# A change to a kernel

A Trainium2 kernel in Tile. Each change is traced through the code before it is run; then its result is given, and at the end why.

## The inputs

From the reference program:

~~~python
D_MODEL = 2048
BATCH = 1
SEQ = 128
DEPTH = 1
DEC_BATCH = 1
DEC_SEQ = 256
PAST_LEN = 128
GRID_W = 64
MLSTM_WIDTH = D_MODEL // 2
N_HEADS = 8
HEAD_DIM = MLSTM_WIDTH // N_HEADS
POOL_WIDTH = D_MODEL - MLSTM_WIDTH
POOL_WINDOWS = (2, 4, 8, 16)
N_POOL_GROUPS = len(POOL_WINDOWS)
POOL_GROUP_DIM = POOL_WIDTH // N_POOL_GROUPS
N_GATES = 4
PROJ_WIDTH = 4 * MLSTM_WIDTH + N_GATES * N_HEADS + POOL_WIDTH
D_FF = 4 * D_MODEL
CHUNK = 128
N_MOD = 6
EPS = 1e-6
kernel_name = "hymba_mlstm_pool_flow_step"
_drawn_inputs = setup_inputs
def setup_inputs(seed: int = 0) -> dict:
    key = jax.random.key(seed)
    ks = jax.random.split(key, 20)
    nrm = jax.random.normal
    f32 = jnp.float32
    x_prompt = nrm(ks[0], (BATCH, SEQ, D_MODEL), f32)
    x_sample = nrm(ks[1], (DEC_BATCH, DEC_SEQ, D_MODEL), f32)
    c = nrm(ks[2], (DEC_BATCH, D_MODEL), f32)
    state_C = 0.5 * nrm(ks[3], (DEC_BATCH, DEPTH, 2, N_HEADS, HEAD_DIM, HEAD_DIM), f32)
    state_n = 0.5 * nrm(ks[4], (DEC_BATCH, DEPTH, 2, N_HEADS, HEAD_DIM), f32)
    state_m = 0.5 * nrm(ks[5], (DEC_BATCH, DEPTH, 2, N_HEADS), f32)
    c_ctx = nrm(ks[6], (D_MODEL,), f32)
    w_in = nrm(ks[7], (DEPTH, D_MODEL, PROJ_WIDTH), f32) * D_MODEL ** -0.5
    ib = 0.1 * nrm(ks[8], (DEPTH, 2, N_HEADS), f32)
    fb = jnp.linspace(3.0, 6.0, N_HEADS, dtype=f32) + 0.1 * nrm(ks[9], (DEPTH, 2, N_HEADS), f32)
    gate_bias = jnp.stack([ib[:, 0], fb[:, 0], ib[:, 1], fb[:, 1]], axis=1)
    mlstm_norm_w = 1.0 + 0.1 * nrm(ks[10], (DEPTH, MLSTM_WIDTH), f32)
    pool_w = nrm(ks[11], (DEPTH, N_POOL_GROUPS, POOL_GROUP_DIM, POOL_GROUP_DIM), f32) * POOL_GROUP_DIM ** -0.5
    pool_scale = 1.0 + 0.1 * nrm(ks[12], (DEPTH, POOL_WIDTH), f32)
    w_out = nrm(ks[13], (DEPTH, MLSTM_WIDTH + POOL_WIDTH, D_MODEL), f32) * (MLSTM_WIDTH + POOL_WIDTH) ** -0.5
    ada_w = nrm(ks[14], (DEPTH, D_MODEL, N_MOD * D_MODEL), f32) * (0.5 * D_MODEL ** -0.5)
    ada_b = 0.02 * nrm(ks[15], (DEPTH, N_MOD * D_MODEL), f32)
    norm_w = 1.0 + 0.1 * nrm(ks[16], (DEPTH, 4, D_MODEL), f32)
    w1 = nrm(ks[17], (DEPTH, D_MODEL, D_FF), f32) * D_MODEL ** -0.5
    w2 = nrm(ks[18], (DEPTH, D_FF, D_MODEL), f32) * D_FF ** -0.5
    return {"x_prompt": x_prompt, "x_sample": x_sample, "c": c,
            "state_C": state_C, "state_n": state_n, "state_m": state_m,
            "c_ctx": c_ctx, "w_in": w_in, "gate_bias": gate_bias, "mlstm_norm_w": mlstm_norm_w,
            "pool_w": pool_w, "pool_scale": pool_scale, "w_out": w_out,
            "ada_w": ada_w, "ada_b": ada_b, "norm_w": norm_w, "w1": w1, "w2": w2}
def setup_inputs(seed=0):
    import zlib
    import numpy as np
    out = dict(_drawn_inputs(seed))
    spreads = {}
    factors = {'state_C': 5.431, 'state_n': 8.0, 'state_m': 8.0, 'mlstm_norm_w': 3.875}
    for name, (base, spread) in spreads.items():
        noise = np.random.default_rng([zlib.crc32(name.encode()), seed]).standard_normal(out[name].shape)
        drawn = base * np.exp(spread * noise) if base else spread * noise
        out[name] = __import__('jax').numpy.asarray(drawn.astype(out[name].dtype))
    for name, factor in factors.items():
        out[name] = (out[name] * factor).astype(out[name].dtype)
    return out
~~~

## The kernel

This version passes the check below. Parts that the changes do not touch are left out, as marked.

~~~python
from contextlib import ExitStack
import concourse.bass as bass
import concourse.tile as tile
from concourse import mybir
from concourse._compat import with_exitstack
F32 = mybir.dt.float32
F32R = mybir.dt.float32r
AF = mybir.ActivationFunctionType
ALU = mybir.AluOpType
AX = mybir.AxisListType
P = 128
D = 2048
KT = D // P
NTOK = 384
NH = 8
M = 1024
DFF = 8192
EPS = 1e-6
WINDOWS = (2, 4, 8, 16)
GROUPS = ((0, 128), (128, 384))
C_ID, C_ONE, C_SEL, C_U, C_NU, C_L, C_NL, C_PC, C_PL = 0, 1, 2, 3, 4, 5, 6, 7, 11
N_CST = 15
N_SLOT = 55
N_W = 4
N_ADA = 4
N_E = 1
ADA_STEPS = (0, 4, 4, 0, 0)
X_ORDER = "aaabaaaaaa"
N_X = 4
RATE_GF = 0.4
RATE_GS = 0.25
S_FIRST, S_LAST, N_LAST = 1, 6, 2
LAG = 4
N_AHEAD = 3
RATES = (1.5, 1.3, 1.3)
GATE_AT = 1, 6, 10
@with_exitstack
def hymba_kernel(
    ctx: ExitStack,
    tc: tile.TileContext,
    x_prompt, x_sample, c, state_C, state_n, state_m, c_ctx, w_in, gate_bias, mlstm_norm_w,
    pool_w, pool_scale, w_out, ada_w, ada_b, norm_w, w1, w2, consts,
    y_prompt, y_sample, new_C, new_n, new_m,
):
    nc = tc.nc
    w_in, w_out, w1, w2, ada_w = w_in[0], w_out[0], w1[0], w2[0], ada_w[0]
    const = ctx.enter_context(tc.tile_pool(name="const", bufs=1))
    wp = ctx.enter_context(tc.tile_pool(name="wp", bufs=3))
    slots = ctx.enter_context(tc.tile_pool(name="slots", bufs=N_SLOT))
    ada_scope = ExitStack()
    adap = ada_scope.enter_context(tc.tile_pool(name="adap", bufs=1, side="right"))
    psum = ctx.enter_context(tc.tile_pool(name="psum", bufs=8, space=bass.MemoryType.PSUM))
    dram = ctx.enter_context(tc.tile_pool(name="dram", bufs=1, space=bass.MemoryType.DRAM))
    def slot(name, dt=F32):
        return slots.tile([P, 386], dt, tag="t", name=name)
    def bank(name):
        return psum.tile([P, 512], F32, tag="ps", name=name)
    cst = const.tile([P, 3, P], F32, name="cst")
# ... lines 59 to 61 left out
    cc = const.tile([P, 2, 16], F32, name="cc")
    vp_scope, pre_scope = ExitStack(), ExitStack()
    vp = vp_scope.enter_context(tc.tile_pool(name="vp", bufs=1))
    pre = pre_scope.enter_context(tc.tile_pool(name="pre", bufs=1))
    prm = pre.tile([P, 2, P], F32, name="prm")
    masks = vp.tile([P, N_CST - 3, P], F32, name="masks")
    nc.scalar.dma_start(cst[:, 0:3], cs_src[:, 0:3])
    vsb = [vp.tile([P, NH, 129], F32, name=f"v{i}") for i in range(3)]
    gsb = vp.tile([P, 3, 32], F32, name="gsb")
    x_tok = [pre.tile([P, D], F32, tag=f"x{i}", name=f"xtok{i}") for i in range(3)]
    nc.sync.dma_start(x_tok[0], x_prompt[0])
    nc.sync.dma_start(cc[:, 0, :], c_ctx.rearrange("(p j) -> p j", j=16))
    nc.sync.dma_start(cc[:, 1, :], c[0].rearrange("(p j) -> p j", j=16))
    for i in (1, 2):
        nc.sync.dma_start(x_tok[i], x_sample[0, (i - 1) * P:i * P])
    nc.gpsimd.dma_start(prm[0:96, 1, :], ada_b[0].rearrange("(r p) -> r p", p=P))
    nc.gpsimd.dma_start(prm[0:64, 0, :], norm_w[0].rearrange("i (k p) -> (i k) p", p=P))
    nc.gpsimd.dma_start(prm[64:72, 0, :], mlstm_norm_w[0].rearrange("(k p) -> k p", p=P))
    nc.gpsimd.dma_start(prm[72:80, 0, :], pool_scale[0].rearrange("(k p) -> k p", p=P))
    gbias = const.tile([P, 32], F32, name="gbias")
    nc.gpsimd.dma_start(gbias, gate_bias[0].rearrange("g h -> (g h)").partition_broadcast(P))
    mprev = const.tile([40, 3], F32, name="mprev")
# ... lines 84 to 86 left out
    mhalf = const.tile([P, 8], F32, name="mhalf")
# ... lines 88 to 90 left out
    cT = adap.tile([P, 16, 38], F32, name="cT")
    nc.vector.memset(cT, 0.0)
    sg = const.tile([P, 2, 16], F32, name="sg")
# ... lines 94 to 98 left out
    prmT = const.tile([P, 176], F32, name="prmT")
# ... lines 100 to 103 left out
    def load_w(pieces, name, n=1024, after=(), later=None):
        raw = wp.tile([P, 1024], F32, tag="raw", name=f"raw_{name}", bufs=3)
        a = pieces[0][1].shape[1]
        rv = raw[:, 0:n].rearrange("p (a b) -> p a b", a=a)
        for off, src in pieces:
            load_w.ins = nc.sync.dma_start(rv[:, :, off:off + src.shape[2]], src).ins
        hi = wp.tile([P, 1024], F32R, tag="hi", name=f"hi_{name}", bufs=N_W)
        lo = wp.tile([P, 1024], F32R, tag="lo", name=f"lo_{name}", bufs=N_W)
        with ExitStack() as es:
            for ins in after:
                es.enter_context(tc.issue_after(ins))
            nc.scalar.activation(hi[:, 0:n], raw[:, 0:n], AF.Copy)
            low = lambda: nc.vector.tensor_tensor(lo[:, 0:n], raw[:, 0:n], hi[:, 0:n].bitcast(F32), op=ALU.subtract)
            if later is None:
                low()
            else:
                later.append(low)
        return (hi[:, 0:n].rearrange("p (a b) -> p a b", a=a), lo[:, 0:n].rearrange("p (a b) -> p a b", a=a))
    def mm3(ps, lh, ll, rh, rl, start, stop):
        nc.tensor.matmul(ps, lh, rh, start=start, stop=False)
        nc.tensor.matmul(ps, lh, rl, start=False, stop=False)
        mm3.ins = nc.tensor.matmul(ps, ll, rh, start=False, stop=stop).ins
    def wview(w):
        return w.rearrange("(k p) n -> p k n", p=P)
    class Feed:
        def __init__(self, gen, rate):
            self.gen, self.rate, self.due = gen, rate, 0.0
        def __call__(self):
            self.due += self.rate
            while self.due >= 1.0:
                self.due -= 1.0
                next(self.gen, None)
        def finish(self):
            for _ in self.gen:
                pass
    steps_done = []
    def gemm_T(w, cols, xs, n, evac, feeds=(), korder=(0, 1, 2, 3), name="g", hold=None):
        wv = wview(w)
        acc = {}
        for g, c0 in enumerate(cols):
            for o in range(2):
                acc[g, o] = bank(f"acc_{name}_{c0}_{o}")
        beside = hold or (lambda ki, g: steps_done[-LAG] if len(steps_done) >= LAG else ())
        for ki, kc in enumerate(korder):
            for g, c0 in enumerate(cols):
                hi, lo = load_w([(0, wv[:, 4 * kc:4 * kc + 4, c0:c0 + 256])], f"{name}_{c0}_{kc}", after=beside(ki, g))
                for k in range(4):
                    xh, xl = xs(4 * kc + k)
                    for o in range(2):
                        mm3(acc[g, o][:, 0:n], hi[:, k, o * P:(o + 1) * P], lo[:, k, o * P:(o + 1) * P],
                            xh[:, 0:n], xl[:, 0:n], ki == 0 and k == 0, ki == 3 and k == 3)
                steps_done.append([])
                for f in feeds:
                    f()
        for g, c0 in enumerate(cols):
            for o in range(2):
                evac(c0 // P + o, acc[g, o])
    def split_T(src, name, n=NTOK):
        hi, lo = slot(f"{name}h", F32R), slot(f"{name}l", F32R)
        nc.scalar.activation(hi[:, 0:n], src, AF.Copy)
        nc.vector.tensor_tensor(lo[:, 0:n], src, hi[:, 0:n].bitcast(F32), op=ALU.subtract)
        return hi, lo
    def rstd_cols(out, ss, n, scale):
        nc.vector.tensor_scalar(out, ss, scale, EPS, op0=ALU.mult, op1=ALU.add)
        nc.gpsimd.tensor_tensor(out, out, mhalf[:, 0:n], op=ALU.pow)
    def bcast_row(col, name, ps=None):
        dg = slot(f"dg_{name}")
        dgv = dg[:, 0:NTOK].rearrange("p (i t) -> p i t", t=P)
        nc.vector.tensor_tensor(dgv, ident.unsqueeze(1).to_broadcast([P, 3, P]), col.unsqueeze(2).to_broadcast([P, 3, P]), op=ALU.mult)
        ps = bank(f"bc_{name}") if ps is None else ps
        nc.tensor.matmul(ps[:, 0:NTOK], ones, dg[:, 0:NTOK], start=True, stop=True)
        return ps
    mod = const.tile([P, 6, KT, 2], F32, name="mod")
    aw = ada_w.rearrange("(p j) n -> p j n", j=16)
    def ada_gate(parts, raws):
        n = len(parts)
        ps = bank("ada_gate")
        for b, (i, k0, _) in enumerate(parts):
            j0 = 0
            while j0 < 16:
                run = []
                for raw in raws:
                    m = min(raw.shape[1], 16 - j0)
                    if m > 0:
                        nc.sync.dma_start(raw[:, 0:m], aw[:, j0:j0 + m, i * D + k0 * P:i * D + k0 * P + 512])
                        run += [(j0 + a, raw[:, a, :]) for a in range(m)]
                        j0 += m
                yield
                for j, slab in run:
                    g = j % 4
                    nc.tensor.matmul(ps[32 * g:32 * g + 32], cT[:, j, 6 - 2 * b:38 - 2 * b], slab,
                                     start=b == 0 and j < 4, stop=b == n - 1 and j >= 12)
                if b < n - 1 or j0 < 16:
                    yield
        yield from ada_rows(parts, ps)
    def ada_mat(parts, tags=("ada",), raws=None):
        n, nk = len(parts), parts[0][2]
        w, nj = nk * P, 8 // nk
        ps = bank(f"ada_{parts[0][0]}_{parts[0][1]}")
        for b, (i, k0, _) in enumerate(parts):
            c0 = i * D + k0 * P
            for j0 in range(0, 16, nj):
                tag = tags[b % len(tags)]
                raw = raws.pop(0) if raws else None
                if raw is None:
                    raw = (wp if tag == "lo" else adap).tile([P, nj, w], F32, tag=tag, name=f"ada_raw_{i}_{k0}_{j0}", bufs=N_W if tag == "lo" else N_ADA)
                    nc.sync.dma_start(raw, aw[:, j0:j0 + nj, c0:c0 + w])
                for a in range(nj):
                    j = j0 + a
                    g = j % 4
                    nc.tensor.matmul(ps[32 * g:32 * g + 32, 0:w], cT[:, j, 6 - 2 * b:38 - 2 * b], raw[:, a, :],
                                     start=b == 0 and j < 4, stop=b == n - 1 and j >= 12)
                if b < n - 1 or j0 + nj < 16:
                    yield
        yield from ada_rows(parts, ps)
    def ada_rows(parts, ps):
        n, nk = len(parts), parts[0][2]
        w = nk * P
        sb = adap.tile([P, 512], F32, tag="adasb", name=f"ada_sb_{parts[0][0]}_{parts[0][1]}", bufs=1)
        with tc.high_priority():
            nc.scalar.activation(sb[:, 0:w], ps[:, 0:w], AF.Copy)
        yield
        at = 256 if w <= 256 else 0
        for k in range(nk):
            nc.tensor.matmul(ps[:, at + 8 * k:at + 8 * k + 2 * n], sb[:, k * P:(k + 1) * P], cst[:, C_SEL, 0:2 * n], start=True, stop=True)
        for b, (i, k0, _) in enumerate(parts):
            ada_finish(i, k0, nk, ps[:, at:at + 8 * nk].rearrange("p (k r) -> p k r", r=8)[:, :, 2 * b:2 * b + 2])
        yield
    def ada_finish(i, k0, nk, ps):
        v = mod[:, i, k0:k0 + nk, :]
        nc.vector.tensor_tensor(
            v, ps,
            abias[:, i, k0:k0 + nk].unsqueeze(2).to_broadcast([P, nk, 2]), op=ALU.add)
        if i in (1, 4):
            w = nw[:, i // 2, k0:k0 + nk].unsqueeze(2).to_broadcast([P, nk, 2])
            nc.vector.scalar_tensor_tensor(v, v, 1.0, w, op0=ALU.add, op1=ALU.mult)
        elif i in (2, 5):
            w = nw[:, 1 if i == 2 else 3, k0:k0 + nk].unsqueeze(2).to_broadcast([P, nk, 2])
            nc.vector.tensor_tensor(v, v, w, op=ALU.mult)
    vec = {}
    def ada_vec(i, c, n):
        acc = vec["acc"].tile([P, 2, n], F32, tag="adaacc", name=f"ada_acc_{i}_{c}", bufs=1)
        c0, nj = i * D + c, vec["slab"] // n
        def load(t):
            raw = vec["pool"].tile([P, nj, n], F32, tag="ada", name=f"ada_raw_{i}_{c}_{t}", bufs=vec["bufs"])
            nc.sync.dma_start(raw, aw[:, nj * t:nj * t + nj, c0:c0 + n])
            return raw
        beside = vec.get("beside", {})
        raw = load(0)
        yield
        for t in range(16 // nj):
            if t in beside:
                next(beside[t], None)
            ahead = load(t + 1) if t < 16 // nj - 1 else None
            for a in range(nj):
                for g in range(2):
                    cj = sg[:, g, nj * t + a:nj * t + a + 1]
                    if t == 0 and a == 0:
                        nc.vector.tensor_scalar(acc[:, g, :], raw[:, a, :], cj, None, op0=ALU.mult)
                    else:
                        nc.vector.scalar_tensor_tensor(acc[:, g, :], raw[:, a, :], cj, acc[:, g, :], op0=ALU.mult, op1=ALU.add)
            raw = ahead
            if ahead is not None:
                yield
        yield
        w = n // 2
        nk = w // P
        if "end" in beside:
            next(beside["end"], None)
        ps = bank(f"adav_{i}_{c}")
        for h in range(2):
            for g in range(2):
                r = 32 * (2 * h + g)
                nc.tensor.matmul(ps[r:r + 32, 0:w], ones[:, 0:32], acc[:, g, h * w:(h + 1) * w], start=True, stop=True)
        sb = vec["pool"].tile([P, 512], F32, tag="adasb", name=f"adav_sb_{i}_{c}", bufs=1)
        nc.scalar.activation(sb[:, 0:w], ps[:, 0:w], AF.Copy)
        yield
        pf = bank(f"adaf_{i}_{c}")
        for k in range(nk):
            nc.tensor.matmul(pf[:, 4 * k:4 + 4 * k], sb[:, k * P:(k + 1) * P], ident[:, 0:P:32], start=True, stop=True)
        for h in range(2):
            ada_finish(i, c // P + nk * h, nk, pf[:, 0:4 * nk].rearrange("p (k r) -> p k r", r=4)[:, :, 2 * h:2 * h + 2])
        yield
    ksteps = [(k, 2) for k in range(0, KT, 2)]
    NS = len(ksteps)
    def first_ada():
        for k0, nk in ksteps:
            if k0 == 0:
                yield from ada_mat([(1, k0, nk)])
                yield from ada_mat([(0, k0, nk)], ("lo",))
            elif k0 == 2:
                yield from ada_mat([(0, k0, nk), (1, k0, nk)])
            else:
                yield from ada_eight(k0)
    def ada_eight(k0):
        ps = bank(f"ada_{k0}")
        raws = []
        for m in (3, 3, 2):
            for _ in range(m):
                i, j0 = divmod(4 * len(raws), 16)
                raw = (spare.pop(0) if len(raws) < 4 else
                       adap.tile([P, 4, 256], F32, tag="ada", name=f"ada_raw_{i}_{k0}_{j0}", bufs=N_ADA))
                if len(raws) < 4:
                    spare.append(raw)
                nc.sync.dma_start(raw, aw[:, j0:j0 + 4, i * D + k0 * P:i * D + k0 * P + 256])
                raws.append(raw)
            if m == 3:
                yield
        for b, i in enumerate((0, 1)):
            for j in range(16):
                g = j % 4
                nc.tensor.matmul(ps[32 * g:32 * g + 32, 0:256], cT[:, j, 6 - 2 * b:38 - 2 * b], raws[4 * i + j // 4][:, j % 4, :],
                                 start=b == 0 and j < 4, stop=b == 1 and j >= 12)
        yield from ada_rows([(0, k0, 2), (1, k0, 2)], ps)
    ada0 = first_ada()
    ssq = const.tile([P, 3, 2], F32, name="ssq")
    junk = wp.tile([P, 1024], F32, tag="hi", name="junk", bufs=N_W)
    rx = const.tile([P, 3], F32, name="rx")
    ss = const.tile([P, 3], F32, name="ss")
    xT_dram = dram.tile([P, KT, NTOK], F32, name="xT_dram")
    xT = [slot(f"xT{k}") for k in range(KT)]
    rbc = pre.tile([P, NTOK], F32, name="rbc")
    def squares(i):
        for q in range(2):
            nc.scalar.activation(junk, x_tok[i][:, q * 1024:(q + 1) * 1024], AF.Square, accum_out=ssq[:, i, q:q + 1])
    def transpose_x(i, k0, on_act):
        ps = bank(f"xt_{i}_{k0}")
        for a in range(4):
            nc.tensor.transpose(ps[:, a * P:(a + 1) * P], x_tok[i][:, (k0 + a) * P:(k0 + a + 1) * P], ident)
        for a in range(4):
            dst, src = xT[k0 + a][:, i * P:(i + 1) * P], ps[:, a * P:(a + 1) * P]
            if on_act:
                nc.scalar.activation(dst, src, AF.Copy)
            else:
                nc.vector.tensor_copy(dst, src)
    squares(0)
    for q in range(4):
        transpose_x(0, 4 * q, q == 3)
    pp = bank("pp")
    nc.tensor.transpose(pp[:, 0:96], prm[0:96, 1, :], ident[0:96, 0:96])
    nc.tensor.transpose(pp[:, 96:176], prm[0:80, 0, :], ident[0:80, 0:80])
    nc.vector.tensor_copy(prmT[:, 80:176], pp[:, 0:96])
    nc.vector.tensor_copy(prmT[:, 0:80], pp[:, 96:176])
    squares(1)
    for q in range(4):
        transpose_x(1, 4 * q, False)
    squares(2)
    for q in range(4):
        if q == 2:
            nc.vector.tensor_reduce(ss, ssq, axis=AX.X, op=ALU.add)
            rstd_cols(rx, ss, 3, 1.0 / D)
        transpose_x(2, 4 * q, q >= 2)
    for op in X_ORDER:
        if op == "a":
            next(ada0)
        else:
            nc.vector.tensor_copy(rbc, bcast_row(rx, "rx")[:, 0:NTOK])
    h = []
    wv_in = wview(w_in)
    U0, V0 = 4 * M + 32, 2 * M
    u_sb = [pre.tile([P, D], F32, tag=f"x{i}", name=f"u{i}") for i in range(3)]
    spare = [t.rearrange("p (j c) -> p j c", c=256) for t in (*(t[:, M:] for t in u_sb), masks[:, 0:8].rearrange("p n q -> p (n q)"))]
    for i in range(3):
        nc.gpsimd.memset(vsb[i][:, :, 128:129], 1.0)
    chunks = [("u", 0, 512), ("u", 512, 512), ("v", 0, 3), ("v", 3, 3), ("v", 6, 2)]
    def make_h(s, between=None):
        ts = []
        for k in range(ksteps[s][0], sum(ksteps[s])):
            t, hi, lo = slot(f"hm{k}"), slot(f"hh{k}", F32R), slot(f"hl{k}", F32R)
            ts.append((k, t, hi, lo))
            for g, (a, b) in enumerate(GROUPS):
                nc.vector.scalar_tensor_tensor(t[:, a:b], xT[k][:, a:b], mod[:, 1, k, g:g + 1], rbc[:, a:b], op0=ALU.mult, op1=ALU.mult)
        if between is not None:
            between()
        for k, t, hi, lo in ts:
            for g, (a, b) in enumerate(GROUPS):
                i1 = nc.scalar.activation(hi[:, a:b], t[:, a:b], AF.Identity, bias=mod[:, 0, k, g:g + 1])
                i2 = nc.vector.scalar_tensor_tensor(lo[:, a:b], t[:, a:b], mod[:, 0, k, g:g + 1], hi[:, a:b].bitcast(F32), op0=ALU.add, op1=ALU.subtract)
            h.append((hi, lo))
        return i1.ins, i2.ins
    def load_chunk(s, ci, after=(), later=None):
        kind, c0, w = chunks[ci]
        ks = slice(ksteps[s][0], sum(ksteps[s]))
        if kind == "u":
            n, pieces = w, [(0, wv_in[:, ks, U0 + c0:U0 + c0 + w])]
        else:
            n, pieces = w * P, [(0, wv_in[:, ks, V0 + c0 * P:V0 + (c0 + w) * P])]
            if c0 == 6:
                pieces.append((n, wv_in[:, ks, 4 * M:4 * M + 32]))
                n += 32
        return load_w(pieces, f"{kind}_{c0}_{s}", ksteps[s][1] * n, after, later) + (n,)
    lo_later = []
    loaded = {0: load_chunk(0, 0, later=lo_later)}
    def load_ahead(m, n):
        for q in range(m, min(m + n, NS * len(chunks))):
            if q not in loaded:
                s, ci = divmod(q, len(chunks))
                loaded[q] = load_chunk(s, ci, h_ins if s == 0 else ())
                if q == NS * len(chunks) - 1:
                    with tc.issue_after(load_w.ins):
                        nc.sync.dma_start(masks, cs_src[:, 3:N_CST])
    h_ins = make_h(0, lambda: next(ada0))
    lo_later[0]()
    order.close()
    order2 = ExitStack()
    order2.enter_context(tc.manual_schedule(engines={mybir.EngineType.PE}))
    for s in range(NS):
        for ci, (kind, c0, w) in enumerate(chunks):
            k0, nk = ksteps[s]
            load_ahead(5 * s + ci, 1 if s == 0 and ci < 2 else N_AHEAD)
            hi, lo, n = loaded.pop(5 * s + ci)
            acc = [bank(f"{kind}_{c0}_{s}_{i}") for i in range(3)]
            ways = ((0, 0), (1, 0), (0, 1))
            for ps in [ways[n:n + 1] for n in range(3)] if s == ci == 0 else [ways]:
                for k in range(nk):
                    for i in range(3):
                        for a, b in ps:
                            nc.tensor.matmul(acc[i][:, 0:n], h[k0 + k][a][:, i * P:(i + 1) * P], (hi, lo)[b][:, k, :],
                                             start=k == 0 and a + b == 0, stop=k == nk - 1 and b == 1)
                    if ci == 3 and k == 0:
                        next(ada0, None)
            if s == ci == 0:
                load_ahead(1, 1)
            for _ in range((ADA_STEPS if s == 0 else (1, 1, 1, 0, 0))[ci]):
                next(ada0, None)
            if ci == 3 and s < NS - 1:
                make_h(s + 1)
            for i in range(3):
                if kind == "u":
                    dst, src = u_sb[i][:, c0:c0 + w], acc[i][:, 0:n]
                else:
                    dst, src = vsb[i][:, c0:c0 + w, 0:128], acc[i][:, 0:w * P].rearrange("p (h e) -> p h e", e=P)
                if s == 0:
                    nc.scalar.activation(dst, src, AF.Copy)
                else:
                    nc.vector.tensor_tensor(dst, src, dst, op=ALU.add)
                if kind == "v" and c0 == 6:
                    nc.vector.tensor_tensor(gsb[:, i, :], acc[i][:, w * P:n], gbias if s == 0 else gsb[:, i, :], op=ALU.add)
    order2.close()
    hx = lambda k: h[k]
    mix = [None] * KT
    def pooling():
        for gi in range(4):
            ph = []
            for ct in range(2):
                ps = bank(f"pool_{gi}_{ct}")
                for i in range(3):
                    c0 = gi * 256 + ct * P
                    nc.tensor.matmul(ps[:, i * P:(i + 1) * P], u_sb[i][:, c0:c0 + P], masks[:, (C_PC if i == 0 else C_PL) + gi - 3, :], start=True, stop=True)
                ph.append(split_T(ps[:, 0:NTOK], f"p{gi}{ct}"))
            hi, lo = load_w([(0, pool_w[0, gi].rearrange("(k p) n -> p k n", p=P))], f"pw{gi}", n=512)
            yield
            for dt_ in range(2):
# ... lines 457 to 461 left out
                t = slot(f"mixp{ch}")
                nc.scalar.activation(t[:, 0:NTOK], ps[:, 0:NTOK], AF.Copy, scale=psc[:, ch:ch + 1])
                mix[8 + ch] = t
            yield
    tokc = ((0, 1, 2), (0, 2, 1))
    last = (127, 0)
    acol = vp.tile([P, 3, 2, 8], F32, name="acol")
    ecol = vp.tile([P, 3, 8, 2], F32, name="ecol")
    gcol = vp.tile([P, 3, 2, 8], F32, name="gcol")
    glast = vp.tile([P, 40], F32, name="glast")
    nT = vp.tile([P, 16], F32, name="nT")
    mrow = vp.tile([104, 3, P], F32R, name="mrow")
    pick = vp.tile([104, 40], F32R, name="pick")
    def gates():
        lf = vp.tile([P, 3, 2, 8], F32, name="lf")
        lt = vp.tile([P, 3, 2, 8], F32, name="lt")
        n_in = vp.tile([16, P], F32, name="n_in")
# ... lines 479 to 486 left out
        for i in range(3):
            nc.vector.scalar_tensor_tensor(lf[:, i], fg[:, i], 0.0, lt[:, i], op0=ALU.min, op1=ALU.subtract)
        aS, bS, mS, gS = [slot(n)[0:104, 0:NTOK].rearrange("p (i t) -> p i t", t=P) for n in ("aS", "bS", "mS", "gS")]
        for t in (aS, bS, mS):
            nc.gpsimd.memset(t, 0.0)
        nc.vector.scalar_tensor_tensor(pick, ident[0:104, 0:40], -1.0, ident[0:104, 64:104], op0=ALU.mult, op1=ALU.subtract)
        yield
        ps_a, ps_b = bank("ps_a"), bank("ps_b")
        tri = ((C_U, C_NU), (C_L, C_NL))
        for i in range(3):
            cols = slice(i * P, (i + 1) * P)
            for part in range(3):
                for d in range(2):
                    r = slice(32 * d, 32 * d + 8)
                    if part == 0:
                        nc.tensor.matmul(ps_a[r, cols], gv[:, i, d, 0, :], ident, start=True, stop=False)
                    elif part == 1:
                        nc.tensor.matmul(ps_a[r, cols], lf[:, i, d, :], masks[:, tri[d][1] - 3, :], start=False, stop=True)
                    else:
                        nc.tensor.matmul(ps_b[r, cols], lf[:, i, d, :], masks[:, tri[d][0] - 3, :], start=True, stop=True)
        for d in range(2):
            r = slice(32 * d, 32 * d + 8)
            nc.vector.tensor_copy(aS[r], ps_a[r, 0:NTOK].rearrange("p (i t) -> p i t", t=P))
            nc.scalar.activation(bS[r], ps_b[r, 0:NTOK].rearrange("p (i t) -> p i t", t=P), AF.Copy)
        mnew = vp.tile([40, 1], F32, name="mnew")
        for s in range(3):
            for d in range(2):
                r, i = slice(32 * d, 32 * d + 8), tokc[d][s]
                src = aS[r, i, :] if d == 0 else aS[r, i, ::-1]
                dst = mS[r, i, :] if d == 0 else mS[r, i, ::-1]
                nc.vector.tensor_tensor_scan(dst, src, src, mprev[r, i:i + 1], op0=ALU.max, op1=ALU.max)
                if s < 2:
                    out = mnew[r] if s == 0 else mprev[r, tokc[d][2]:tokc[d][2] + 1]
                    nc.vector.tensor_tensor(out, bS[r, i, last[d]:last[d] + 1], mS[r, i, last[d]:last[d] + 1], op=ALU.add)
                    if s == 0:
                        nc.gpsimd.dma_start(new_m[0, 0, d, :].unsqueeze(1), mnew[r])
        nc.scalar.activation(mrow, mS, AF.Copy)
        for d in range(2):
            r = slice(32 * d, 32 * d + 8)
            nc.vector.tensor_tensor(mrow[64 + 32 * d:72 + 32 * d], mS[r], mrow[r].bitcast(F32), op=ALU.subtract)
        for i in (1, 2):
            nc.scalar.activation(gS[0:40, i, :], mS[0:40, i, :], AF.Exp, scale=-1.0, bias=mprev[:, i:i + 1])
        nc.vector.tensor_tensor(bS[0:40], bS[0:40], mS[0:40], op=ALU.add)
        nc.scalar.activation(bS[0:40], bS[0:40], AF.Exp, scale=-1.0)
        gd = vp.tile([40, 40], F32, name="gd")
# ... lines 532 to 534 left out
        yield
        for src, dst in ((aS, acol), (bS, ecol), (gS, gcol)):
            ps = bank("ps_col")
            i0 = 1 if dst is gcol else 0
            for i in range(i0, 3):
                nc.tensor.transpose(ps[:, i * 40:(i + 1) * 40], src[0:40, i, :], ident[0:40, 0:40])
            pv = ps[:, 0:120].rearrange("p (i r) -> p i r", r=40)
            for d in range(2):
                out = dst[:, :, :, d] if dst is ecol else dst[:, i0:, d, :]
                nc.vector.tensor_copy(out, pv[:, i0:, 32 * d:32 * d + 8])
        ps = bank("ps_n0")
        nc.tensor.transpose(ps[:, 0:16], n_in, ident[0:16, 0:16])
        nc.tensor.matmul(ps[:, 16:56], ones[0:40, :], gd, start=True, stop=True)
        nc.vector.tensor_copy(nT, ps[:, 0:16])
        nc.vector.tensor_copy(glast, ps[:, 16:56])
        yield
    q_sb, k_sb = [None] * NH, [None] * NH
    QS = 128.0 ** -0.5
    nout = vp.tile([P, 2, 8], F32, name="nout")
    ssh = vp.tile([P, 3, 8], F32, name="ssh")
    rsh = vp.tile([P, 3, 8], F32, name="rsh")
    def evac_q(t, ps):
        s = slot(f"q{t}")
        nc.scalar.activation(s[:, 0:NTOK], ps[:, 0:NTOK], AF.Copy, scale=QS)
        q_sb[t] = s
    def evac_k(t, ps):
        s = slot(f"k{t}")
        nc.scalar.activation(s[:, 0:NTOK], ps[:, 0:NTOK], AF.Copy)
        k_sb[t - 8] = s
    def attention(hp):
        h0 = 2 * hp
        C0, C1, hss = {}, {}, {}
        e = att.tile([P, 2, 2, 3, P], F32, tag="e", name=f"e_{hp}", bufs=N_E)
        for d in range(2):
            t = att.tile([P, 2, 129], F32, tag="C", name=f"C0_{hp}_{d}", bufs=5)
# ... lines 570 to 572 left out
        ws4 = att.tile([P, 4, 2], F32, tag="ws", name=f"ws_{hp}")
        steps = ((0, 0), (0, 1), (1, 0), (2, 1))
        def decays(d, hl):
            ps = bank(f"mb_{hp}_{d}_{hl}")
            c = 32 * d + h0 + hl
            nc.tensor.matmul(ps[:, 0:NTOK].rearrange("p (i t) -> p i t", t=P), pick[:, c:c + 1].to_broadcast([104, P]), mrow, start=True, stop=True)
            for i in range(3):
                nc.scalar.activation(e[:, d, hl, i, :], ps[:, i * P:(i + 1) * P], AF.Exp, bias=acol[:, i, d, h0 + hl:h0 + hl + 1])
        for d in range(2):
            for hl in range(2):
                decays(d, hl)
        for n, (i, d) in enumerate(steps):
            nc.vector.tensor_copy(ws4[:, n], e[:, d, :, i, last[d]])
        for d in range(2):
# ... lines 587 to 590 left out
        def scores(i, sp):
            for hl in range(2):
                nc.tensor.matmul(sp[:, hl * P:(hl + 1) * P], k_sb[h0 + hl][:, i * P:(i + 1) * P], q_sb[h0 + hl][:, i * P:(i + 1) * P], start=True, stop=True)
        def keys(i, sp):
            for hl in range(2):
                nc.tensor.transpose(sp[:, hl * P:(hl + 1) * P], k_sb[h0 + hl][:, i * P:(i + 1) * P], ident)
        def weigh(i, sp):
            v = e[:, :, :, i, :]
            nc.vector.tensor_tensor(v, sp.rearrange("p (h t) -> p h t", t=P).unsqueeze(1).to_broadcast([P, 2, 2, P]), v, op=ALU.mult)
        def weighted(i, d, sp):
            ws = ws4[:, steps.index((i, d))]
            wk = att.tile([P, 2, P], F32, tag="wk", name=f"wk_{hp}_{i}_{d}", bufs=4)
            for hl in range(2):
                nc.scalar.activation(wk[:, hl, :], sp[:, hl * P:(hl + 1) * P], AF.Copy, scale=ws[:, hl:hl + 1])
            return wk
        def update(i, d, wk):
            out = att.tile([P, 2, 129], F32, tag="C", name=f"C1_{hp}_{i}_{d}", bufs=5)
            ps = bank(f"cu_{hp}_{i}_{d}")
            pv = ps[:, 0:258].rearrange("p (h e) -> p h e", e=129)
            for hl in range(2):
                nc.tensor.matmul(pv[:, hl, :], wk[:, hl, :], vsb[i][:, h0 + hl, :], start=True, stop=True)
            if i == 0:
                steps_done[-1].append(nc.scalar.activation(out, pv, AF.Copy).ins)
            else:
                for hl in range(2):
                    nc.vector.scalar_tensor_tensor(out[:, hl, :], C0[d][:, hl, :], glast[:, 32 * d + h0 + hl:32 * d + h0 + hl + 1], pv[:, hl, :], op0=ALU.mult, op1=ALU.add)
            return out
        def outputs(i):
            hs = att.tile([P, 2, P], F32, tag="hs", name=f"hs_{hp}_{i}", bufs=3)
            for hl in range(2):
# ... lines 621 to 623 left out
                for d in range(2):
                    nc.tensor.matmul(num[:, d], e[:, d, hl, i, :], vsb[i][:, hd, :], start=True, stop=True)
                if i > 0:
                    pi = bank(f"inter_{hp}_{i}_{hl}")
                    iv = pi[:, 0:260].rearrange("p (d e) -> p d e", e=130)[:, :, 0:129]
                    intra, num = num, att.tile([P, 2, 129], F32, tag="num", name=f"nsb_{hp}_{i}_{hl}", bufs=2)
# ... lines 630 to 635 left out
                unread = (num if i > 0 else att.tile([P, 2, 129], F32, tag="num", name=f"sq_{hp}_{hl}", bufs=2))[:, 1, 0:128]
                dn = att.tile([P, 2], F32, tag="dn", name=f"dn_{hp}_{i}_{hl}", bufs=4)
# ... lines 638 to 683 left out
    def mid_vec():
        for i, q in ((4, 0), (4, 1), (3, 0), (3, 1), (2, 0)):
            yield from ada_vec(i, 1024 * q, 1024)
    ada2 = Feed(mid_vec(), RATES[0])
    def qk(g, feeds):
        gemm_T(w_in, [g * 256], hx, NTOK, evac_q, feeds, name="q")
        gemm_T(w_in, [M + g * 256], hx, NTOK, evac_k, feeds, name="k")
    def store_xT():
        for k in range(KT):
            with tc.issue_after(load_w.ins):
                nc.sync.dma_start(xT_dram[:, k, :], xT[k][:, 0:NTOK])
            yield
# ... lines 696 to 704 left out
    accp = acc_scope.enter_context(tc.tile_pool(name="accp", bufs=1, side="right", reuse_waits="tile"))
    vec.update(pool=adap, acc=accp, slab=1024, bufs=N_ADA)
    att = att_scope.enter_context(tc.tile_pool(name="att", bufs=2, reuse_waits="tile"))
    gslab = att.tile([P, 1, 512], F32, name="gslab", bufs=1)
# ... lines 709 to 716 left out
    def evac_o(t, ps):
        hd = t - 24
        s = slot(f"sig{hd}")[:, 0:NTOK]
        nc.scalar.activation(s, ps[:, 0:NTOK], AF.Sigmoid)
        nc.vector.tensor_tensor(mix[hd][:, 0:NTOK], mix[hd][:, 0:NTOK], s, op=ALU.mult)
    def split_pool():
        for k in range(8, 16):
            mixs[k] = split_T(mix[k][:, 0:NTOK], f"mx{k}")
            mix[k] = None
            yield
# ... lines 727 to 731 left out
    ps = bank("ps_nout")
    nc.tensor.transpose(ps[0:16, 0:P], nout.rearrange("p d h -> p (d h)"), ident)
    n_o = vp.tile([16, P], F32, name="n_o")
# ... lines 735 to 740 left out
    mlp = ctx.enter_context(tc.tile_pool(name="mlp", bufs=2, reuse_waits="tile"))
    y = [mlp.tile([P, D], F32, name=f"y{i}", bufs=1) for i in range(3)]
    xb_scope = ExitStack()
    xbp = xb_scope.enter_context(tc.tile_pool(name="xbp", bufs=1, side="right", reuse_waits="tile"))
# ... lines 745 to 748 left out
    sqa, sqs = slot("sqa"), []
    def accumulate_sq(src, acc, first, name):
        if first:
            nc.scalar.activation(acc[:, 0:NTOK], src, AF.Square)
        else:
            t = slot(f"sq_{name}")
            nc.scalar.activation(t[:, 0:NTOK], src, AF.Square)
            nc.vector.tensor_tensor(acc[:, 0:NTOK], acc[:, 0:NTOK], t[:, 0:NTOK], op=ALU.add)
    def evac_mo(t, ps):
        if t < KT - 2:
            accumulate_sq(ps[:, 0:NTOK], sqa, t == 0, f"mo{t}")
        else:
            sqs.append(slot(f"sq_mo{t}"))
            with tc.high_priority():
                nc.scalar.activation(sqs[-1][:, 0:NTOK], ps[:, 0:NTOK], AF.Square)
        mo[t] = ps
        for u in ((t,) if t < KT - 2 else () if t == KT - 2 else (KT - 2, KT - 1)):
            m = slot(f"mo{u}")
            nc.scalar.activation(m[:, 0:NTOK], mo[u][:, 0:NTOK], AF.Copy)
            mo[u] = m
# ... lines 769 to 778 left out
    for _ in mat:
        pass
    vec.pop("beside")
    def token_rstd_rows(accs, name, between=None):
        ps = bank(f"tr_{name}")
# ... lines 784 to 788 left out
        r = const.tile([P, 3], F32, name=f"r_{name}")
# ... lines 790 to 797 left out
    gf_dram = dram.tile([32, P], F32, name="gf_dram")
    def norm_h2():
        for k, (hi, lo) in enumerate(h2):
            t = mlp.tile([P, NTOK], F32, tag="z", name=f"h2n{k}", bufs=4)
            nc.vector.tensor_tensor(t, hi[:, 0:NTOK].bitcast(F32), lo[:, 0:NTOK].bitcast(F32), op=ALU.add)
            nc.vector.tensor_tensor(t, t, r2bc, op=ALU.mult)
            for g, (a, b) in enumerate(GROUPS):
                sh = mod[:, 3, k, g:g + 1]
                nc.scalar.activation(hi[:, a:b], t[:, a:b], AF.Identity, bias=sh)
                nc.vector.scalar_tensor_tensor(lo[:, a:b], t[:, a:b], sh, hi[:, a:b].bitcast(F32), op0=ALU.add, op1=ALU.subtract)
            yield
    z_even = []
    def evac_pair(t, ps):
        z = relu_first(t, ps) if t < 10 else mlp.tile([P, NTOK], F32, tag="z", name=f"z{t}", bufs=4)
# ... lines 812 to 817 left out
        z0, s = z_even.pop(), mlp.tile([P, NTOK], F32, tag="z", name=f"s{t}", bufs=4)
# ... lines 819 to 824 left out
        else:
            s3, d = mlp.tile([P, NTOK], F32, tag="z", name=f"d{t}", bufs=4), slot(f"hd{t}", F32R)
# ... lines 827 to 836 left out
        yield from ada_mat([(5, 0, 2), (5, 2, 2)], raws=early)
# ... lines 838 to 843 left out
        ps = bank("gfT")
# ... lines 845 to 854 left out
    def fill():
        with tc.issue_after(token_rstd_rows.ins):
            for _ in range(4):
                next(gfg)
# ... lines 859 to 863 left out
    x1_dram = dram.tile([3, 4, 32, D], F32, name="x1_dram")
    x1_blk = x1_dram.rearrange("i q t c -> t (i q) c")
    def make_h2(k):
        if k < KT - N_X:
            hi, lo = slot(f"h2h{k}", F32R), slot(f"h2l{k}", F32R)
        else:
            hi, lo = (mlp.tile([P, 386], F32R, name=f"h2{c}{k}", bufs=1) for c in "hl")
# ... lines 871 to 882 left out
    def hx2(k):
        while len(h2) <= k:
            make_h2(len(h2))
        return h2[k]
    def square_x1(k, eng):
        if k == 0:
            nc.scalar.activation(sqb[:, 0:NTOK], mo[k][:, 0:NTOK], AF.Square)
            return
        t = slot(f"sq_x1{k}")
        nc.scalar.activation(t[:, 0:NTOK], mo[k][:, 0:NTOK], AF.Square)
        eng.tensor_tensor(sqb[:, 0:NTOK], sqb[:, 0:NTOK], t[:, 0:NTOK], op=ALU.add)
    def store_x1():
        for k in range(KT):
            t = xbp.tile([P, NTOK], F32, tag="x1b", name=f"x1b{k}", bufs=2)
            nc.vector.transpose(t, mo[k][:, 0:NTOK])
            for b in range(4):
                c0 = k * P + 32 * b
                nc.gpsimd.dma_start(x1_blk[:, :, c0:c0 + 32], t[32 * b:32 * b + 32, :].rearrange("p (s c) -> p s c", c=32))
            mo[k] = None
            yield
    hid = {}
    r2bc = const.tile([P, NTOK], F32, name="r2bc")
    def relu_first(t, ps):
        z = mlp.tile([P, NTOK], F32, tag="z", name=f"z{t}", bufs=4)
        bz = mlp.tile([P, 2], F32, tag="bz", name=f"bz{t}")
        nc.vector.tensor_copy(bz, ps[:, 384:386])
        nc.vector.tensor_tensor(z, ps[:, 0:NTOK], r2bc, op=ALU.mult)
        for g, (a, b) in enumerate(GROUPS):
            nc.scalar.activation(z[:, a:b], z[:, a:b], AF.Relu, bias=bz[:, g:g + 1])
        return z
    def evac_hid(t, ps):
        z = relu_first(t, ps)
        nc.vector.tensor_tensor(z, z, z, op=ALU.mult)
        hid[t] = split_T(z, f"hid{t}")
    w2v = wview(w2)
    def mlp_mm(acc, k, t, xh, xl, hi, lo, ch):
        s = slice(t * P, (t + 1) * P)
        nc.tensor.matmul(acc, xh[:, s], hi, start=k == 8 * ch, stop=False)
        nc.tensor.matmul(acc, xh[:, s], lo, start=False, stop=False)
        nc.tensor.matmul(acc, xl[:, s], hi, start=False, stop=k == 8 * ch + 7)
# ... lines 923 to 964 left out
    def gate_late():
        while True:
            with tc.issue_after(late[0]):
                if next(gfg, "end") == "end":
                    return
            yield
# ... lines 971 to 976 left out
    def load_tail():
        for a, b in pieces:
            for g in range(2):
                gf[g, a] = slot(f"gf{g}_{a}")
                nc.gpsimd.dma_start(
                    gf[g, a][:, 0:b - a].rearrange("p (k c) -> p k c", c=P),
                    gf_dram.rearrange("(k g) c -> g k c", g=2)[g, a // P:b // P].partition_broadcast(P))
        for i in range(3):
            for a, b in pieces:
                x1t[i, a] = slot(f"x1t{i}_{a}")
                nc.gpsimd.dma_start(x1t[i, a][:, 0:b - a], x1_dram[i].rearrange("q t c -> (q t) c")[:, a:b])
    ssy = mlp.tile([P, 3, 5], F32, name="ssy", bufs=1)
    ry = mlp.tile([P, 3], F32, name="ry", bufs=1)
    def done(i, a, b, side=iter(())):
        jk = vec["pool"].tile([P, 512], F32, tag="adasb", name=f"jky{i}_{a}")
        n = a // 512 + (a % 512 > 0)
        nc.scalar.activation(jk[:, 0:b - a], y[i][:, a:b], AF.Square, accum_out=ssy[:, i, n:n + 1])
        next(side, None)
        for c, d in pieces:
            lo, hi = max(a, c), min(b, d)
            if lo < hi:
                nc.vector.tensor_tensor(y[i][:, lo:hi], y[i][:, lo:hi], gf[min(i, 1), c][:, lo - c:hi - c], op=ALU.mult)
    def norm_y(i, n):
        r = ry[:, i:i + 1]
        nc.vector.tensor_reduce(r, ssy[:, i, 0:n], axis=AX.X, op=ALU.add)
        rstd_cols(r, r, 1, 1.0 / D)
    def residual(i):
        dst = y_prompt[0] if i == 0 else y_sample[0, (i - 1) * P:i * P]
        for n, (a, b) in enumerate(pieces):
            nc.vector.scalar_tensor_tensor(y[i][:, a:b], y[i][:, a:b], ry[:, i:i + 1], x1t[i, a][:, 0:b - a], op0=ALU.mult, op1=ALU.add)
            (nc.sync if n % 2 else nc.scalar).dma_start(dst[:, a:b], y[i][:, a:b])
            yield
# ... lines 1009 to 1029 left out
        for _ in side:
            pass
    def mlp_seven(ch, n, strp, r16, r7, feeds=()):
        k0, c0, first = 8 * ch, 512 * n, ch == S_FIRST
        raws = {}
        for m, (r, c) in enumerate(((0, 0), (1, 0), (1, 1), (0, 1))):
            pool, tag = ((wp, "raw"), (strp, "raw2"))[m % 2]
            raws[r, c] = pool.tile([P, 1024], F32, tag=tag, name=f"w2_{ch}_{n}_{r}{c}", bufs=3 - m % 2)
# ... lines 1038 to 1041 left out
        def split(raw, name):
            hi = wp.tile([P, 1024], F32R, tag="hi", name=f"hi_{ch}_{n}_{name}", bufs=N_W)
            lo = wp.tile([P, 1024], F32R, tag="lo", name=f"lo_{ch}_{n}_{name}", bufs=N_W)
            nc.scalar.activation(hi, raw, AF.Copy)
            nc.vector.tensor_tensor(lo, raw, hi.bitcast(F32), op=ALU.subtract)
            return hi, lo
        def product(m, half, row, tok, w, start=True, stop=True, js=range(4)):
            acc = banks[m][:, 256 * half:256 * half + 256]
            for j in js:
# ... lines 1051 to 1059 left out
            if tok:
                for f in feeds:
                    f()
        def add(dst, m, half=None):
            src = banks[m] if half is None else banks[m][:, 256 * half:256 * half + 256]
            nc.vector.tensor_tensor(dst, src, dst, op=ALU.add)
# ... lines 1066 to 1102 left out
    def seven_done(n, r16, r7):
        tt = nc.vector.tensor_tensor
        ys = [y[i][:, 512 * n:512 * n + 512] for i in range(3)]
        r1, r6, v = r16[:, n, 0:256], r16[:, n, 256:], r7[:, n]
        tt(ys[1][:, 0:256], ys[1][:, 0:256], r1, op=ALU.add)
        tt(r6, r6, r1, op=ALU.add)
        tt(v, v, r6, op=ALU.add)
        tt(r6, r6, ys[2][:, 256:], op=ALU.add)
        tt(ys[1][:, 256:], ys[1][:, 256:], r6, op=ALU.add)
        y2 = ys[2].rearrange("p (a q) -> p a q", a=2)
        tt(y2, y2, v.unsqueeze(1).to_broadcast([P, 2, 256]), op=ALU.add)
    def w1_group(g, feeds=(), n=NTOK):
        gemm_T(w1, [grp(g)], hx2, n, evac_pair, feeds, name="w1")
    for ch in range(8):
# ... lines 1117 to 1122 left out
        elif ch <= S_LAST:
            if ch == S_FIRST:
# ... lines 1125 to 1130 left out
                strp = str_scope.enter_context(tc.tile_pool(name="strp", bufs=1, side="right", reuse_waits="tile"))
                vec.update(pool=strp, acc=strp, slab=512, bufs=3, half=False)
                ff.rate = RATE_GS
                r16, r7 = strp.tile([P, 4, 512], F32, name="r16"), strp.tile([P, 4, 256], F32, name="r7")
# ... lines 1135 to 1148 left out
            def done_late():
                for n in range(N_LAST):
                    seven_done(n, r16, r7)
                    yield
                    for i in range(3):
                        done(i, 512 * n, 512 * n + 512)
                        yield
# ... lines 1156 to 1181 left out
    return np.concatenate(mats, axis=1)
_INS = ['x_prompt', 'x_sample', 'c', 'state_C', 'state_n', 'state_m', 'c_ctx', 'w_in', 'gate_bias', 'mlstm_norm_w',
        'pool_w', 'pool_scale', 'w_out', 'ada_w', 'ada_b', 'norm_w', 'w1', 'w2', 'consts']
_OUTS = [((1, 128, 2048), 'float32'), ((1, 256, 2048), 'float32'), ((1, 1, 2, 8, 128, 128), 'float32'),
         ((1, 1, 2, 8, 128), 'float32'), ((1, 1, 2, 8), 'float32')]
def kernel(**inputs):
# ... lines 1188 to 1195 left out
    for name in _INS:
        a = _np.ascontiguousarray(inputs[name])
        arrays[f"in_{name}_dram"] = a
        args.append(nc.dram_tensor(f"in_{name}_dram", a.shape, _mybir.dt.from_np(a.dtype), kind="ExternalInput").ap())
    for i, (shape, dtype) in enumerate(_OUTS):
        dt = _mybir.dt.from_np(_np.dtype(dtype))
        args.append(nc.dram_tensor(f"out_{i}_dram", shape, dt, kind="ExternalOutput").ap())
# ... lines 1203 to 1207 left out
~~~

## The check

Each version is built for the chip and then run in the instruction-level simulator with its race detector on. The run must end, and the outputs must be finite and agree with the reference within bounds. A version can fail by a data race, a semaphore race, a deadlock, NaN or inf, wrong values, a read of memory that it has not written, or a refusal by the build. The simulator fills memory that was never written with NaN and refuses most reads of bytes that still belong to an earlier tile. Tile gives a tile its slot at its first write; tiles of one tag take their slots in the order in which the code first writes them, while other ready work may be reordered; a deadlock over slots is found when the kernel is built. The race detector takes semaphore waits and drains, with what follows from them, as order. Queue order serves between TensorE's matmuls and transposes, except in the row-tile case below; on another engine it does not order a compute instruction's write after an earlier compute instruction's read, whatever the distance. It also counts as data races, when nothing orders them, two engines on one PSUM bank and 32-partition quadrant, reads included; two matmuls from different row tiles of one tiling mode into one bank and quadrant; and two Pool instructions in which different Q7 cores both read or both write the same 16 partitions, the cores being counted from each operand's start partition. A wait on an engine's compute instruction covers its earlier compute instructions. Most reads of SBUF or PSUM bytes last written under another tensor's name are refused, padding included.

## Change 1, to the kernel above

~~~diff
--- before.py
+++ after.py
@@ -25,7 +25,7 @@
 N_ADA = 4
 N_E = 1
 ADA_STEPS = (0, 4, 4, 0, 0)
-X_ORDER = "aaabaaaaaa"
+X_ORDER = "aaxabaxaaxaxax"
 N_X = 4
 RATE_GF = 0.4
 RATE_GS = 0.25
@@ -292,7 +292,7 @@
                 yield from ada_mat([(1, k0, nk)])
                 yield from ada_mat([(0, k0, nk)], ("lo",))
             elif k0 == 2:
-                yield from ada_mat([(0, k0, nk), (1, k0, nk)])
+                yield from ada_mat([(0, k0, nk), (1, k0, nk)], raws=[None] * 4 + spare)
             else:
                 yield from ada_eight(k0)
     def ada_eight(k0):
@@ -326,36 +326,42 @@
     def squares(i):
         for q in range(2):
             nc.scalar.activation(junk, x_tok[i][:, q * 1024:(q + 1) * 1024], AF.Square, accum_out=ssq[:, i, q:q + 1])
-    def transpose_x(i, k0, on_act):
+    xt_late = []
+    def transpose_x(i, k0, on_act, later=False):
         ps = bank(f"xt_{i}_{k0}")
         for a in range(4):
             nc.tensor.transpose(ps[:, a * P:(a + 1) * P], x_tok[i][:, (k0 + a) * P:(k0 + a + 1) * P], ident)
-        for a in range(4):
-            dst, src = xT[k0 + a][:, i * P:(i + 1) * P], ps[:, a * P:(a + 1) * P]
-            if on_act:
-                nc.scalar.activation(dst, src, AF.Copy)
-            else:
-                nc.vector.tensor_copy(dst, src)
+        def copy():
+            for a in range(4):
+                dst, src = xT[k0 + a][:, i * P:(i + 1) * P], ps[:, a * P:(a + 1) * P]
+                if on_act:
+                    nc.scalar.activation(dst, src, AF.Copy)
+                else:
+                    nc.vector.tensor_copy(dst, src)
+        if later:
+            xt_late.append(copy)
+        else:
+            copy()
     squares(0)
-    for q in range(4):
-        transpose_x(0, 4 * q, q == 3)
+    for q in range(2):
+        transpose_x(0, 4 * q, False)
     pp = bank("pp")
     nc.tensor.transpose(pp[:, 0:96], prm[0:96, 1, :], ident[0:96, 0:96])
     nc.tensor.transpose(pp[:, 96:176], prm[0:80, 0, :], ident[0:80, 0:80])
     nc.vector.tensor_copy(prmT[:, 80:176], pp[:, 0:96])
     nc.vector.tensor_copy(prmT[:, 0:80], pp[:, 96:176])
     squares(1)
-    for q in range(4):
-        transpose_x(1, 4 * q, False)
+    transpose_x(1, 0, False)
     squares(2)
-    for q in range(4):
-        if q == 2:
-            nc.vector.tensor_reduce(ss, ssq, axis=AX.X, op=ALU.add)
-            rstd_cols(rx, ss, 3, 1.0 / D)
-        transpose_x(2, 4 * q, q >= 2)
+    transpose_x(2, 0, False)
+    nc.vector.tensor_reduce(ss, ssq, axis=AX.X, op=ALU.add)
+    rstd_cols(rx, ss, 3, 1.0 / D)
+    x_rest = [(1, 4, False), (1, 8, True), (1, 12, True), (2, 4, False), (2, 8, False), (2, 12, True), (0, 8, False, True), (0, 12, True, True)]
     for op in X_ORDER:
         if op == "a":
             next(ada0)
+        elif op == "x":
+            transpose_x(*x_rest.pop(0))
         else:
             nc.vector.tensor_copy(rbc, bcast_row(rx, "rx")[:, 0:NTOK])
     h = []
@@ -375,7 +381,9 @@
                 nc.vector.scalar_tensor_tensor(t[:, a:b], xT[k][:, a:b], mod[:, 1, k, g:g + 1], rbc[:, a:b], op0=ALU.mult, op1=ALU.mult)
         if between is not None:
             between()
-        for k, t, hi, lo in ts:
+        for n, (k, t, hi, lo) in enumerate(ts):
+            if s == 0:
+                hi_first[n]()
             for g, (a, b) in enumerate(GROUPS):
                 i1 = nc.scalar.activation(hi[:, a:b], t[:, a:b], AF.Identity, bias=mod[:, 0, k, g:g + 1])
                 i2 = nc.vector.scalar_tensor_tensor(lo[:, a:b], t[:, a:b], mod[:, 0, k, g:g + 1], hi[:, a:b].bitcast(F32), op0=ALU.add, op1=ALU.subtract)
@@ -392,8 +400,12 @@
                 pieces.append((n, wv_in[:, ks, 4 * M:4 * M + 32]))
                 n += 32
         return load_w(pieces, f"{kind}_{c0}_{s}", ksteps[s][1] * n, after, later) + (n,)
-    lo_later = []
-    loaded = {0: load_chunk(0, 0, later=lo_later)}
+    raw0 = wp.tile([P, 2, 512], F32, tag="raw", name="raw_u_first", bufs=3)
+    hi0, lo0 = (wp.tile([P, 2, 512], F32R, tag=t, name=f"{t}_u_first", bufs=N_W) for t in ("hi", "lo"))
+    for k in range(2):
+        nc.sync.dma_start(raw0[:, k, :], wv_in[:, k, U0:U0 + 512])
+    hi_first = [lambda k=k: nc.scalar.activation(hi0[:, k, :], raw0[:, k, :], AF.Copy) for k in range(2)]
+    loaded = {0: (hi0, lo0, 512)}
     def load_ahead(m, n):
         for q in range(m, min(m + n, NS * len(chunks))):
             if q not in loaded:
@@ -402,8 +414,13 @@
                 if q == NS * len(chunks) - 1:
                     with tc.issue_after(load_w.ins):
                         nc.sync.dma_start(masks, cs_src[:, 3:N_CST])
-    h_ins = make_h(0, lambda: next(ada0))
-    lo_later[0]()
+    def shift_rows():
+        next(ada0)
+        transpose_x(*x_rest.pop(0))
+    h_ins = make_h(0, shift_rows)
+    nc.vector.tensor_tensor(lo0, raw0, hi0.bitcast(F32), op=ALU.subtract)
+    for copy in xt_late:
+        copy()
     order.close()
     order2 = ExitStack()
     order2.enter_context(tc.manual_schedule(engines={mybir.EngineType.PE}))
~~~

### Trace

1. The hunks, in order.
- `X_ORDER` becomes `"aaxabaxaaxaxax"`: it sets the number of `next(ada0)` calls and adds a letter `x`.
- `first_ada`, `k0 == 2`: `raws=[None] * 4 + spare`; touches tag `ada`, `u_sb[i][:, 1024:]`, `masks[:, 0:8]`.
- `transpose_x` gains `later` and `xt_late`. Four calls stay up front; eight move into `x_rest`. Touches `xT[k]`, `x_tok`, tag `ps`.
- `make_h` calls `hi_first[n]()` at `s == 0`: ScalarE writes of `hi0`.
- The first chunk is built by hand: `raw0`, `hi0`, `lo0`, each `[128, 2, 512]`, tags `raw`, `hi`, `lo`.
- `shift_rows` does one `next(ada0)` and one `x_rest.pop(0)`; then the `lo0` subtraction and the `xt_late` loop.

2. Letter count. The string splits as `aax`, `ab`, `ax`, `aax`, `ax`, `ax`: 14 letters, a = 2+1+1+2+1+1 = 8, x = 1+0+1+1+1+1 = 5, b = 1. The old string `"aaabaaaaaa"` has nine `a`. The lines from `ada0 = first_ada()` to the `s` loop are all printed and hold no further `next(ada0)` besides the one in `shift_rows`.

3. The generator by hand. For `ada_mat([(1, 0, 2)])`: `n = 1`, `nk = 2`, `w = 256`, `nj = 4`, `j0` = 0, 4, 8, 12. The line `if b < n - 1 or j0 + nj < 16: yield` yields after `j0` = 0, 4, 8.
- Calls 1 to 3: `j0` = 0, 4, 8.
- Call 4: `j0 = 12`, then the copy to `sb` in `ada_rows`, yield.
- Call 5: selector matmuls and `ada_finish(1, 0, 2, ...)`, which writes `mod[:, 1, 0:2, :]`.
- Calls 6 to 8: `ada_mat([(0, 0, 2)], ("lo",))`, `j0` = 0, 4, 8.
- Call 9: `j0 = 12` and the copy to `sb`.
- Call 10: `ada_finish(0, 0, 2, ...)`, which writes `mod[:, 0, 0:2, :]`.

The old code made nine calls plus the one in `between`, ten in all, which confirms the count against the old constant. The new code makes 8 + 1 = 9.

4. Is `mod[:, 1, 0:2]` written before the first half of `make_h(0)`? Call 5 is the fifth `a`, inside the `X_ORDER` loop, and `rbc` is written at `b`. `xT[0]` and `xT[1]` get their three column blocks from `transpose_x(0, 0)`, `(1, 0)` and `(2, 0)`. These reads are covered.

5. Is `mod[:, 0, 0:2]` written before the second half? After `between()` the generator stands at call 9. The loop then traces `nc.scalar.activation(hi[:, a:b], t[:, a:b], AF.Identity, bias=mod[:, 0, k, g:g + 1])` and the VectorE `scalar_tensor_tensor` with the same scalar, for k = 0, 1 and g = 0, 1. The only printed writer of `mod` is `ada_finish`, and its call for `i = 0, k0 = 0` comes at call 10. With `ADA_STEPS = (0, 4, 4, 0, 0)` that is traced at `s = 0, ci = 1`. In program order it follows the reads, so Tile orders it as a write after them. The tile has its slot from call 5, but these four columns were never written: both engines read unwritten bytes, which the simulator holds as NaN, into `h[0]` and `h[1]`. This happens on every schedule.

6. The `raws` argument. `spare` is looked up when the generator reaches that line, at call 11, after `spare = [...]` is defined, so the name resolves. In `ada_mat`:
`raw = raws.pop(0) if raws else None`, then `if raw is None:` guards both the tile and `nc.sync.dma_start(raw, ...)`.
- `b = 0`: four `None`, four fresh `ada` tiles against `N_ADA = 4`, each loaded.
- `b = 1`: `raw` is `u0[:, 1024:]`, `u1[:, 1024:]`, `u2[:, 1024:]`, `masks[:, 0:8]` in turn. None is `None`, so no DMA is issued.

`ada_eight` loads its `spare` entries itself; `ada_mat` does not.

7. Who wrote those bytes before the matmuls read `raw[:, a, :]`? Calls: `ci = 1` makes 10 to 13, `ci = 2` makes 14 to 17, `ci == 3 and k == 0` makes 18. Calls 15, 16, 17 read `u0`, `u1`, `u2` at columns 1024 to 2047. The chunks `("u", 0, 512)` and `("u", 512, 512)` write only columns 0 to 1023. `u_sb[i]` shares tag `x{i}` with `x_tok[i]` in `pre`, `bufs=1`, so the upper half was last written by the DMA into `xtok{i}`. That is a read of bytes last written under another tensor's name, which the check refuses. Call 18 reads `masks[:, 0:8]`, whose load is traced only at `q == 39` and whose first `ada_eight` write comes later than call 18: unwritten as well.

8. The lost call carries on. The `k0 = 2` group has eight slab trips with seven yields (calls 11 to 17), the copy at call 18 and `ada_finish` at call 19. `make_h(1)` is traced at `s = 0, ci = 3`, after call 18 and zero `ADA_STEPS`. It reads `mod[:, 1, 2:4]` and `mod[:, 0, 2:4]` before call 19 writes them, a second unwritten read of `mod`.

9. Coverage of `xT`. Up front: (0,0), (0,4), (1,0), (2,0). Pops: five in the loop, (1,4), (1,8), (1,12), (2,4), (2,8), and one in `shift_rows`, (2,12). Six of eight entries are taken. `(0, 8, False, True)` and `(0, 12, True, True)` stay in the list, so `xt_late` is empty and `for copy in xt_late` traces nothing. `xT[8..15][:, 0:128]` is never written. `make_h(4)`, traced at `s = 3, ci = 3`, reads `xT[8][:, 0:128]` for `g = 0`; `store_xT` reads it too. This fault comes later than steps 5 and 7.

10. The hand-built chunk. `raw0` is 2·512·4 = 4096 bytes per partition, equal to the `[P, 1024]` tiles of its tag. Two DMAs fill `k` = 0 and 1, float32 to float32, with no cast on the sync queue. `hi_first` is defined before `make_h(0, shift_rows)` is called, and `n` = 0, 1 writes both halves of `hi0`. The subtraction into `lo0` is traced after both and has its two SBUF inputs at partition 0. `loaded[0] = (hi0, lo0, 512)` fits `(hi, lo)[b][:, k, :]`. The removed `load_w` call had `after=()`, so no ordering edge goes with it; `load_w.ins` is set again by chunk 1.

11. Slots. Tag `lo` has four buffers, taken by the slabs of calls 6 to 9. `lo0` needs the first of them, freed by the matmuls of call 6, which are traced earlier and do not depend on `lo0`. Tag `hi` holds `junk` and `hi0`. For `ps`, every transpose that is traced has its copies at once, on one engine per bank. The bank `ada_0_0` stays live until call 10, beside three `acc` banks for `ci = 0` and three for `ci = 1`: seven of eight. `u_sb[i]` takes its slot after readers of `x_tok[i]` that are all traced before the `s` loop. No cycle shows in the printed lines. The definition of `order` is left out.

12. Weighing. Four faults are certain on every schedule, all reads of memory not written under the tile's name. First met is `mod[:, 0, 0:2]` in `make_h(0)` (step 5), which yields NaN if the run goes past it. Next, still within `s = 0` and long before any output, the matmuls of calls 15 to 17 read `u_sb` bytes that belong to `xtok`, which stops the run by refusal (step 7). Steps 8 and 9 follow. The build may object to `masks` being read before its first write, but no printed line shows that. The forecast is a failure by a read of unwritten or foreign memory, with a NaN report at the `mod` read as the nearest alternative.

Verdict before the run: it reads memory that it has not written, or goes out of bounds (chance of passing: 1 in 100).

### Result

The version read memory that it had not written, or went out of bounds.

~~~text
RuntimeError: Attempt to read data for sbuf tensor mod_118 (id: 23) accessed memory that's uninitialized
~~~

## Trying a fix

Step 5 found this: `mod_118` is tile `mod`, read at `mod[:, 0, 0:2]` one `next(ada0)` early. A repair supplies the tenth call, and with it steps 7 and 9's missing slab loads and transposes; the added `a` also settles step 8.

~~~diff
--- before.py
+++ after.py
@@ -26,5 +26,5 @@
 N_E = 1
 ADA_STEPS = (0, 4, 4, 0, 0)
-X_ORDER = "aaxabaxaaxaxax"
+X_ORDER = "aaxabaxaaxaxaxaxx"
 N_X = 4
 RATE_GF = 0.4
@@ -293,4 +293,6 @@
                 yield from ada_mat([(0, k0, nk)], ("lo",))
             elif k0 == 2:
+                for q, raw in enumerate(spare):
+                    nc.sync.dma_start(raw, aw[:, 4 * q:4 * q + 4, D + k0 * P:D + k0 * P + 256])
                 yield from ada_mat([(0, k0, nk), (1, k0, nk)], raws=[None] * 4 + spare)
             else:
~~~

Nine `a` plus the call in `shift_rows` make ten; seven `x` plus its pop empty the eight entries, so both late copies are traced. The four slabs are loaded at call 11, after the first write of each `u_sb[i]`, into columns no `u` chunk uses. The two late banks stay live only until their copies, which are traced before any `acc` bank. The main risk is the left-out `order` definition: a fixed engine order could expose a slot deadlock. Passing is likely. Chance of passing: 85 in 100.

The patched version passed the check.

The pass confirms that call count, slab loads and pops together suffice in the check; no hunk was tested alone, and the patched version was not run on a chip. The patch cures the fault: each write is traced before its reader. It keeps the deferred transposes and the spare slabs, and gives up issuing those four loads one per call, since all four are now issued at call 11.

## Why change 1 failed

A read is covered only if its write is traced earlier, and here the generator's call count decides that: `ada_finish(0, 0, 2, ...)` runs at call 10. Before the change, nine `a` plus the call in `between` put it ahead of the second half of `make_h(0)`.

Two further rules come from the code. A caller that passes non-`None` entries in `raws` to `ada_mat` has to load them itself, and every entry of `x_rest` has to be popped: the two late ones before the `xt_late` loop, the others before the first reader of the `xT` columns that they write.

By the code, a chip would take stale SBUF bytes as the shift of `h[0]` and `h[1]` and give wrong outputs (not run).

The trace in hindsight. Step 5 decided it, resting on the counts of steps 2 and 3. Two claims about the run were false: step 5 had NaN flow into `h[0]` and `h[1]`, and step 12 named the `u_sb` reads of calls 15 to 17 as what stops the run, whereas it stopped at a read of `mod`. The simulator stops at the unwritten read instead of carrying NaN onward, and the build did not refuse the early read of `masks`. The message does not separate the `mod` read of step 5 from that of step 8; both come from the same lost call. The faults of steps 6, 7 and 9 hold in the code, but the failing run does not show them, and the patched version mended them in the same try. Step 11 rested partly on `order`, whose definition is left out, and said so; the pass of the patched version shows no slot deadlock there.

To carry over. When a change edits a schedule string or loop that drives a generator with `next(...)`, count the calls against the generator's yields and confirm that the call which writes a buffer is still traced before that buffer's first reader. Repeat the count for later consumers, since one lost call shifts all that follow.
